# A change to a kernel

A Trainium2 kernel in raw Bass. Each change is traced through the code before it is run; then its result is given, and at the end why.

## The inputs

From the reference program:

~~~python
D_MODEL = 1024
BATCH = 1
SEQ = 256
DEPTH = 2
N_HEADS = 8
HEAD_DIM = D_MODEL // N_HEADS
ROT_DIM = HEAD_DIM // 4
ROPE_THETA = 500000.0
D_FF = ((8 * D_MODEL // 3 + 255) // 256) * 256
MOBA_BLOCK = 256
MOBA_TOPK = 3
MOBA_Q_CHUNK = 64
SB_Q_BLOCK = 128
N_A_LAYERS = DEPTH // 2
N_B_LAYERS = DEPTH - N_A_LAYERS
DEEPNORM_ALPHA = (2.0 * DEPTH) ** 0.25
DEEPNORM_BETA = (8.0 * DEPTH) ** -0.25
LN_EPS = 1e-5
N_SUB = 3
NEG_INF = -1e30
kernel_name = 'yoco_moba_stickbreak_macaron_deepnorm_adaln'
_drawn_inputs = setup_inputs
def setup_inputs(seed: int = 0) -> dict:
    key = jax.random.key(seed)
    ks = jax.random.split(key, 14)
    d, f = D_MODEL, D_FF
    nrm = jax.random.normal
    return {
        'x': nrm(ks[0], (BATCH, SEQ, d), jnp.float32),
        'c': nrm(ks[1], (BATCH, d), jnp.float32),
        'w_ada': nrm(ks[2], (DEPTH, d, 3 * N_SUB * d), jnp.float32) * (0.1 * d ** -0.5),
        'b_ada': nrm(ks[3], (DEPTH, 3 * N_SUB * d), jnp.float32) * 0.01,
        'ln_g': 1.0 + 0.02 * nrm(ks[4], (DEPTH, N_SUB, d), jnp.float32),
        'ln_b': 0.02 * nrm(ks[5], (DEPTH, N_SUB, d), jnp.float32),
        'w_ffn_in': nrm(ks[6], (DEPTH, 2, d, 2 * f), jnp.float32) * d ** -0.5,
        'w_ffn_out': nrm(ks[7], (DEPTH, 2, f, d), jnp.float32) * (f ** -0.5 * DEEPNORM_BETA),
        'w_qkv_a': nrm(ks[8], (N_A_LAYERS, d, 3 * d), jnp.float32) * d ** -0.5,
        'w_q_b': nrm(ks[9], (N_B_LAYERS, d, d), jnp.float32) * d ** -0.5,
        'w_kv_ada': nrm(ks[10], (d, 2 * d), jnp.float32) * (0.1 * d ** -0.5),
        'b_kv_ada': nrm(ks[11], (2 * d,), jnp.float32) * 0.01,
        'w_kv_b': nrm(ks[12], (d, 2 * d), jnp.float32) * d ** -0.5,
        'w_o': nrm(ks[13], (DEPTH, d, d), jnp.float32) * (d ** -0.5 * DEEPNORM_BETA),
    }
def setup_inputs(seed=0):
    import zlib
    import numpy as np
    out = dict(_drawn_inputs(seed))
    spreads = {}
    factors = {'b_ada': 8.0, 'b_kv_ada': 8.0}
    for name, (base, spread) in spreads.items():
        noise = np.random.default_rng([zlib.crc32(name.encode()), seed]).standard_normal(out[name].shape)
        drawn = base * np.exp(spread * noise) if base else spread * noise
        out[name] = __import__('jax').numpy.asarray(drawn.astype(out[name].dtype))
    for name, factor in factors.items():
        out[name] = (out[name] * factor).astype(out[name].dtype)
    return out
~~~

## The kernel

This version passes the check below. Parts that the changes do not touch are left out, as marked.

~~~python
from contextlib import ExitStack
import numpy as np
import concourse.bass as bass
from concourse import mybir
F32 = mybir.dt.float32
F32R = mybir.dt.float32r
BF16 = mybir.dt.bfloat16
ACT = mybir.ActivationFunctionType
ALU = mybir.AluOpType
AX = mybir.AxisListType
P = 128
D = 1024
SEQ = 256
KT = D // P
TT = SEQ // P
HEADS = 8
DH = D // HEADS
ROT = DH // 4
DFF = 2816
STEPS = DFF // 256
LOOPS = (STEPS - 3) // 2
DEPTH = 2
ALPHA = (2.0 * DEPTH) ** 0.25
EPS = 1e-5
SCALE = DH ** -0.5
CH = 2048
RAW = 6
STAGED = 8
SPL = 3
MODS = 9
FFN_CHUNKS = 3 * STEPS
N_FFN = [0] * 4
N_FFN[0] = 0
N_QKV = N_FFN[0] + FFN_CHUNKS
N_WO = [N_QKV + 12, 0]
N_FFN[1] = N_WO[0] + 4
N_KV = N_FFN[1] + FFN_CHUNKS
N_FFN[2] = N_KV + 8
N_Q = N_FFN[2] + FFN_CHUNKS
N_WO[1] = N_Q + 4
N_FFN[3] = N_WO[1] + 4
N_ALL = N_FFN[3] + FFN_CHUNKS
KV = 2
ORDER = [(0, 0), (0, 1), (0, 3), (0, 4), (0, 6), (0, 7), (0, 2), (0, 5),
         (KV, 0), (KV, 1), (1, 0), (1, 1), (0, 8),
         (1, 3), (1, 4), (1, 6), (1, 7), (1, 2), (1, 5), (1, 8)]
UNITS = len(ORDER)
BIAS_AT = [{0: 0, KV: MODS, 1: MODS + 2}[layer] + j for layer, j in ORDER]
def unit(layer, j):
    return ORDER.index((layer, j))
H_OF = [(unit(0, 0), unit(0, 1), None),
        (unit(0, 3), unit(0, 4), 0),
        (unit(0, 6), unit(0, 7), 1),
        (unit(KV, 0), unit(KV, 1), 2),
        (unit(1, 0), unit(1, 1), None),
        (unit(1, 3), unit(1, 4), 3),
        (unit(1, 6), unit(1, 7), 4)]
GATE_OF = [unit(0, 2), unit(0, 5), unit(0, 8), unit(1, 2), unit(1, 5), unit(1, 8)]
def kept(u):
    return sum(v not in GATE_OF for v in range(u + 1))
FIRST_UNIT = [unit(0, 3), unit(KV, 0), unit(1, 3), None]
# ... lines 62 to 70 stand in the diff
H_OF_FFN = [0, 2, 4, 6]
def build(nc, x, c, w_ada, b_ada, ln_g, ln_b, w_ffn_in, w_ffn_out, w_qkv_a, w_q_b,
          w_kv_ada, b_kv_ada, w_kv_b, w_o, consts, out):
    ctx = ExitStack()
    with ctx:
        def sb(name, shape, dt=F32):
            return ctx.enter_context(nc.sbuf_tensor(name, shape, dt))
        def sem(name):
            return ctx.enter_context(nc.semaphore(name))
        raw = sb("raw", [P, RAW, CH])
        w_hi = sb("w_hi", [P, SPL, CH], F32R)
        w_lo = sb("w_lo", [P, SPL, CH], F32R)
        ada = sb("ada", [P, 2, 2, 1024])
        acc = sb("acc", [P, 1024])
        bias0 = sb("bias0", [P, 1024])
        x_sb = sb("x_sb", [P, TT, D])
        hT_hi = sb("hT_hi", [P, KT, SEQ], F32R)
        hT_lo = sb("hT_lo", [P, KT, SEQ], F32R)
        a_hi = sb("a_hi", [P, 2, 2, SEQ], F32R)
        a_lo = sb("a_lo", [P, 2, 2, SEQ], F32R)
        tmp = sb("tmp", [P, 1536])
        h_full = sb("h_full", [P, KT, P])
        gate = sb("gate", [P, D])
        g_row = sb("g_row", [P, D])
        b_row = sb("b_row", [P, D])
        qT = sb("qT", [P, HEADS, SEQ])
        kT = sb("kT", [P, HEADS, SEQ])
        v_sb = sb("v_sb", [P, TT, D])
        cst = sb("cst", [P, C_ALL])
        modT = sb("modT", [P, UNITS, KT])
        coef = sb("coef", [P, len(H_OF), 2, KT])
        rowsT = sb("rowsT", [P, 256])
        cond = sb("cond", [P, 8])
        total = sb("total", [P, TT + 1])
        nmean = sb("nmean", [P, TT])
        sq = sb("sq", [P, TT])
        sd = sb("sd", [P, TT])
        rstd = sb("rstd", [P, TT])
        neg_ones = sb("neg_ones", [P, P])
        zeros = sb("zeros", [P, 512], BF16)
        masks = sb("masks", [P, 3, P], BF16)
        eps_t = sb("eps_t", [P, 1])
        mx = sb("mx", [P, HEADS, 2])
        nmx = sb("nmx", [P, HEADS, 2])
        rs = sb("rs", [P, HEADS, 2])
        rinv = sb("rinv", [P, HEADS, 2])
        lnT = rowsT[:, 0:96].rearrange("p (r n) -> p r n", r=2)
        biasT = rowsT[:, 96:256].rearrange("p (u k) -> p u k", k=KT)
        acc0 = tmp[:, 512:1536]
        ident = cst[:, C_ID:C_ID + P]
        tri = cst[:, C_TRI:C_TRI + P]
        causal = cst[:, C_CAUSAL:C_CAUSAL + P]
        strict = cst[:, C_STRICT:C_STRICT + P]
        keep = cst[:, C_KEEP:C_KEEP + P]
# ... lines 125 to 137 stand in the diff
        gu = [psum[:, 0, :], psum[:, 1, :]]
        misc = [psum[:, 2, :], psum[:, 3, :]]
        misc2 = psum[:, 2:4, :].rearrange("p b n -> p (b n)")
        y = [psum[:, 4 + i, :] for i in range(4)]
        y_tok = [psum[:, 4 + 2 * t:6 + 2 * t, :].rearrange("p b n -> p (b n)") for t in range(TT)]
        tr_bank = [misc, y[0:2]]
        start_bank = [y[2:4], y[0:2]]
        raw_in = [sem(f"raw_in{i}") for i in range(RAW)]
        w_hi_ready = sem("w_hi_ready")
        w_lo_ready = sem("w_lo_ready")
        w_used = sem("w_used")
        ada_in = [sem(f"ada_in{i}") for i in range(2)]
        staged_in = [sem(f"staged_in{i}") for i in range(3)]
        bias_in = sem("bias_in")
        acc_steps = sem("acc_steps")
        unit_out = sem("unit_out")
        mod_ready = sem("mod_ready")
        second_half_kept = sem("second_half_kept")
        masks_ready = sem("masks_ready")
        cst_in = sem("cst_in")
        x_in = sem("x_in")
        c_in = sem("c_in")
        rows_in = sem("rows_in")
        set_up = sem("set_up")
        cond_ready = sem("cond_ready")
        rows_turned = sem("rows_turned")
        rows_ready = sem("rows_ready")
        ln_row_in = sem("ln_row_in")
        turned = sem("turned")
        h_act = sem("h_act")
        h_dve = sem("h_dve")
        h_hi_ready = sem("h_hi_ready")
        h_lo_ready = sem("h_lo_ready")
        coef_ready = sem("coef_ready")
        silu_ready = sem("silu_ready")
        a_ready = sem("a_ready")
        a_hi_ready = sem("a_hi_ready")
        a_lo_ready = sem("a_lo_ready")
        gate_ready = sem("gate_ready")
        kv_tile_done = sem("kv_tile_done")
        y_ready = sem("y_ready")
        dve_step = sem("dve_step")
        mean_ready = sem("mean_ready")
        sq_ready = sem("sq_ready")
        sd_ready = sem("sd_ready")
        xn_ready = sem("xn_ready")
        centre_done = sem("centre_done")
        x_scaled_done = sem("x_scaled_done")
# ... lines 186 to 192 stand in the diff
        exp_done = sem("exp_done")
        prob_ready = sem("prob_ready")
        probT_ready = sem("probT_ready")
        probT_kept = sem("probT_kept")
        pv_ready = sem("pv_ready")
        yT_hi_ready = sem("yT_hi_ready")
        yT_lo_ready = sem("yT_lo_ready")
        z_ready = sem("z_ready")
        abs_done = sem("abs_done")
        expn_done = sem("expn_done")
        ln1p_done = sem("ln1p_done")
        keepsum_ready = sem("keepsum_ready")
        stick_ready = sem("stick_ready")
        weight_ready = sem("weight_ready")
        def bank_of(i):
            return start_bank if i == 0 else tr_bank
        block = ctx.enter_context(nc.Block())
        def rows_by_tile(w):
            return w.rearrange("(k p) n -> p k n", p=P)
        def ada_view(w):
            return w.rearrange("(p k) n -> p k n", k=8)
        def columns_chunk(w, start):
            return [rows_by_tile(w)[:, half * 4:half * 4 + 4, bass.ds(start, 256)] for half in range(2)]
        def inner_chunk(w, start):
            return [rows_by_tile(w)[:, :, bass.ds(start + half * DFF, P)] for half in range(2)]
        def rows_chunk(w, start):
            return [rows_by_tile(w[bass.ds(start + half * P, P), :]) for half in range(2)]
        def staged(m):
            if m < RAW:
                return raw[:, m, :].rearrange("p (k n) -> p k n", k=2), raw_in[m]
            return ada[:, m % 2, :, :], staged_in[m % 2]
        PROJ = ([(N_QKV + i, w_qkv_a[0], 256 * i) for i in range(12)],
                [(N_KV + i, w_kv_b, 256 * i) for i in range(8)],
                [(N_Q + i, w_q_b[0], 256 * i) for i in range(4)])
        taken = {}
        for f in range(4):
            steps = [(1 + 2 * b + i, ((1, 1, 0))) for b in range(LOOPS) for i in range(2)] if FIRST_UNIT[f] is not None else []
            for s, counts in steps + [(STEPS - 2, (2, 1, 1))]:
                for i in range(3):
                    taken[N_FFN[f] + 3 * s + 2 + i] = counts[i]
        for i in range(2, 6):
# ... lines 234 to 236 left out
        @block.sync
        def _(sp):
# ... lines 239 to 258 left out
            def load(n, halves):
# ... lines 260 to 263 left out
                for half, src in enumerate(halves):
                    dst = raw[:, n % RAW, half * (CH // 2):(half + 1) * (CH // 2)]
# ... lines 266 to 272 left out
            def load_ffn(f):
                w_in, w_out, n = w_ffn_in[f // 2, f % 2], w_ffn_out[f // 2, f % 2], N_FFN[f]
                load(n, inner_chunk(w_in, 0))
                load(n + 1, inner_chunk(w_in, P))
                for s in range(1, STEPS):
                    load_step(w_in, w_out, n, s)
                    if f == 0 and s == 2:
                        sp.dma_start(cst[:, P:], consts[:, P:]).then_inc(cst_in, 16)
                load(n + FFN_CHUNKS - 1, rows_chunk(w_out, DFF - 256))
            def load_wo(layer):
                for j in range(4):
                    load(N_WO[layer] + j, rows_chunk(w_o[layer], 256 * j))
            sp.dma_start(cond[:, :], c.rearrange("a (p k) -> p (a k)", k=8)).then_inc(c_in, 16)
            for m in range(STAGED):
                dst, landed = staged(m)
                src = ada_view(w_ada[0])[:, 2 * (m % 4):2 * (m % 4) + 2, D * (m // 4):D * (m // 4 + 1)]
                if m < STAGED - 1:
                    sp.dma_start(dst, src).then_inc(landed, 16)
                else:
                    sp.dma_start(dst[:, 0, :], src[:, 0, :]).then_inc(landed, 16)
                    sp.dma_start(dst[:, 1, :], src[:, 1, :]).then_inc(staged_in[2], 16)
                if m == 3:
                    sp.dma_start(cst[:, 0:P], consts[:, 0:P]).then_inc(cst_in, 16)
            for t in range(TT):
                sp.dma_start(x_sb[:, t, :], x[0, t * P:(t + 1) * P, :]).then_inc(x_in, 16)
            load_ffn(0)
            for n, w, at in PROJ[0]:
                load(n, columns_chunk(w, at))
            load_wo(0)
            load_ffn(1)
            for n, w, at in PROJ[1]:
                load(n, columns_chunk(w, at))
            load_ffn(2)
            for n, w, at in PROJ[2]:
                load(n, columns_chunk(w, at))
            load_wo(1)
            load_ffn(3)
            refill(N_ALL + RAW)
            for t in range(TT):
                for half in range(2):
                    sp.wait_ge(x_ready, 2 * 5 + 2 * t + half + 1)
# ... lines 314 to 319 stand in the diff
                act.wait_ge(raw_in[n % RAW], 32 * (n // RAW + 1) + 16 + 32 * turn)
                if n >= SPL:
                    act.wait_ge(w_used, n + at - SPL + 1)
                nc.scalar.activation(w_hi[:, n % SPL, :], raw[:, n % RAW, :], ACT.Copy).then_inc(w_hi_ready, 1)
            def silu(f, n, s, t, at=0):
                act.wait_ge(w_used, (n + 3 * s - 1 if s else n) + t + 1 + at)
                nc.scalar.activation(silu_t[:, t, :], gu[t][:, 0:SEQ], ACT.Silu).then_inc(silu_ready, 1)
            def inner_hi(f, s, t, turn=0):
                act.wait_ge(a_ready, 2 * STEPS * f + 2 * s + t + 1 + 4 * turn)
                nc.scalar.activation(a_hi[:, s % 2, t, :], a_full[:, t, :], ACT.Copy).then_inc(a_hi_ready, 1)
            def ffn_step(f, n, s, at=0, turn=0):
                for t in range(2):
                    silu(f, n, s, t, at)
                    split_hi(n + 3 * s + 2 + t, at, turn)
                    inner_hi(f, s, t, turn)
                split_hi(n + 3 * s + 4, at, turn)
            def ffn(f):
                first_unit = FIRST_UNIT[f]
                n = N_FFN[f]
                ffn_step(f, n, 0)
                with act.Fori(0, LOOPS) as b:
                    for s in (1, 2):
                        ffn_step(f, n, s, at=6 * b, turn=b)
                    if first_unit is not None:
                        keep_unit(b + first_unit)
                load_ln_rows(NORM_OF_FFN[f])
                ffn_step(f, n, STEPS - 2)
                s = STEPS - 1
                silu(f, n, s, 0)
                split_hi(n + 3 * s + 2)
                inner_hi(f, s, 0)
                silu(f, n, s, 1)
                if f < 3:
                    split_hi(n + 3 * s + 3)
                inner_hi(f, s, 1)
                nc.scalar.preload_act_table(ACT.Sqrt)
                keep_gate(NORM_OF_FFN[f])
            def keep_unit(u, tiles=KT):
                act.wait_ge(unit_out, u + 1)
                for k in range(tiles):
                    src = misc[k // 4][:, (k % 4) * P:(k % 4 + 1) * P]
# ... lines 361 to 396 left out
            def h_hi_pair(i, pair):
                act.wait_ge(h_act if pair < 2 else h_dve, 3 * i + 2 + pair % 2)
                k = 2 * pair
                nc.scalar.activation(hT_hi[:, k:k + 2, P:SEQ], h_fulls[1][:, k:k + 2, :], ACT.Copy)\
# ... lines 401 to 415 left out
            def keep_yT(layer, h):
                act.wait_ge(pv_ready, HEADS * layer + h + 1)
                nc.scalar.activation(hT_hi[:, h, :], gu[h % 2][:, 0:SEQ], ACT.Copy).then_inc(yT_hi_ready, 1)
            nc.scalar.preload_act_table(ACT.Silu)
            for r, w in enumerate((ln_g, ln_b)):
                act.dma_start(tmp[0:48, r * P:(r + 1) * P], w.rearrange("l s (k p) -> (l s k) p", p=P))\
                   .then_inc(rows_in, 16)
            for block_, row, b, first, rows in ((0, 0, b_ada[0], 0, 72), (0, 72, b_kv_ada, 0, 8),
                                                (1, 0, b_kv_ada, 8, 8), (1, 8, b_ada[1], 0, 72)):
                act.dma_start(tmp[row:row + rows, (2 + block_) * P:(3 + block_) * P],
# ... lines 426 to 429 left out
            nc.scalar.activation(rowsT[:, :], misc[1][:, 0:256], ACT.Copy).then_inc(rows_ready, 1)
# ... lines 431 to 440 left out
            for i in range(8):
# ... lines 442 to 447 left out
                nc.scalar.activation((qT, kT)[i // 4][:, 2 * (i % 4):2 * (i % 4) + 2, :],
                                     gu[i % 2].rearrange("p (h t) -> p h t", h=2), ACT.Copy).then_inc(proj_kept, 1)
            nc.scalar.preload_act_table(ACT.Exp)
            def keep_v(i):
                act.wait_ge(w_used, n + 8 + i + 1)
                nc.scalar.activation(v_sb[:, :, 256 * i:256 * i + 256],
                                     gu[i % 2].rearrange("p (t n) -> p t n", t=2), ACT.Copy).then_inc(proj_kept, 1)
# ... lines 455 to 462 left out
            def keep_probT(h):
                act.wait_ge(probT_ready, h + 1)
                nc.scalar.activation(qT[:, h, :], y[2 + h % 2][:, 0:SEQ], ACT.Copy)
                nc.scalar.activation(kT[:, h, 0:P], y[2 + h % 2][:, SEQ:384], ACT.Copy).then_inc(probT_kept, 1)
# ... lines 467 to 489 left out
            for i in range(8):
# ... lines 491 to 500 left out
                if i < 4:
                    nc.scalar.activation(kT[:, 2 * i:2 * i + 2, :], gu[i % 2].rearrange("p (h t) -> p h t", h=2),
                                         ACT.Copy).then_inc(proj_kept, 1)
                else:
                    nc.scalar.activation(v_sb[:, :, 256 * (i - 4):256 * (i - 4) + 256],
                                         gu[i % 2].rearrange("p (t n) -> p t n", t=2), ACT.Copy)\
                      .then_inc(proj_kept, 1)
# ... lines 508 to 524 left out
            for i in range(4):
# ... lines 526 to 533 left out
                nc.scalar.activation(qT[:, 2 * i:2 * i + 2, :], gu[i % 2].rearrange("p (h t) -> p h t", h=2),
                                     ACT.Copy, scale=SCALE).then_inc(proj_kept, 1)
# ... lines 536 to 556 left out
        @block.vector
        def _(dve):
            steps = [0]
            def own(instruction):
                steps[0] += 1
                instruction.then_inc(dve_step, 1)
                dve.wait_ge(dve_step, steps[0])
# ... lines 564 to 567 left out
            def accumulate(u, q, gate_i=None):
# ... lines 569 to 579 left out
                for r in range(2):
# ... lines 581 to 583 left out
                    if q == 0 and r == 0:
                        if gate_i is None:
                            nc.vector.tensor_scalar(sums, src[:, r, :], factor, None, ALU.mult).then_inc(acc_steps, 1)
# ... lines 587 to 592 left out
                    nc.vector.scalar_tensor_tensor(out=sums, in0=src[:, r, :], scalar=factor, in1=base,
                                                   op0=ALU.mult, op1=ALU.add).then_inc(acc_steps, 1)
            def coefficients(i):
# ... lines 596 to 599 left out
                own(nc.vector.tensor_tensor(both, both, biasT[:, BIAS_AT[shift]:BIAS_AT[scale] + 1, :], ALU.add))
# ... lines 601 to 606 left out
                own(nc.vector.scalar_tensor_tensor(out=b, in0=modT[:, scale, :], scalar=1.0, in1=b_t,
                                                   op0=ALU.add, op1=ALU.mult))
                own(nc.vector.tensor_tensor(b, b, modT[:, shift, :], ALU.add))
                nc.vector.scalar_tensor_tensor(out=a, in0=modT[:, scale, :], scalar=1.0, in1=g_t,
                                               op0=ALU.add, op1=ALU.mult).then_inc(coef_ready, 1)
            def inner(f, s, t, turn=0):
                dve.wait_ge(silu_ready, 2 * STEPS * f + 2 * s + t + 1 + 4 * turn)
                nc.vector.tensor_tensor(a_full[:, t, :], gu[t][:, SEQ:2 * SEQ], silu_t[:, t, :], ALU.mult)\
# ... lines 615 to 651 left out
            def h_modulate(i, t, lo_too=False):
                dve.wait_ge(turned, 4 * i + 2 * t + 2)
                dve.wait_ge(coef_ready, i + 1)
                for k in range(KT // 2, KT):
                    last = nc.vector.tensor_scalar(h_fulls[t][:, k, :], bank_of(i)[t][1][:, (k - 4) * P:(k - 3) * P],
                                                   coef[:, i, 0, k:k + 1], coef[:, i, 1, k:k + 1], ALU.mult, ALU.add)
# ... lines 658 to 667 left out
            def h_lo_half(i, half):
                dve.wait_ge(h_hi_ready, 6 * i + half + 1)
                nc.vector.tensor_tensor(hT_lo[:, 4 * half:4 * half + 4, 0:P],
                                        h_fulls[0][:, 4 * half:4 * half + 4, :],
                                        hT_hi[:, 4 * half:4 * half + 4, 0:P].bitcast(F32),
                                        ALU.subtract).then_inc(h_lo_ready, 1)
            def h_lo_pair(i, pair):
                dve.wait_ge(h_hi_ready, 6 * i + 2 + pair + 1)
                k = 2 * pair
                nc.vector.tensor_tensor(hT_lo[:, k:k + 2, P:SEQ], h_fulls[1][:, k:k + 2, :],
                                        hT_hi[:, k:k + 2, P:SEQ].bitcast(F32), ALU.subtract).then_inc(h_lo_ready, 1)
            def residual(t, c0, width, part):
                cols = slice(c0, c0 + width)
                own(nc.vector.tensor_tensor(z[:, t, cols], y_tok[t][:, cols], gate[:, cols], ALU.mult))
                own(nc.vector.scalar_tensor_tensor(out=z[:, t, cols], in0=x_sb[:, t, cols], scalar=ALPHA,
                                                   in1=z[:, t, cols], op0=ALU.mult, op1=ALU.add,
                                                   accum_out=total[:, part:part + 1]))
            def residual_first(i):
# ... lines 686 to 688 left out
                nc.vector.tensor_scalar(nmean[:, 0:1], total[:, 0:1], -1.0 / D, None, ALU.mult).then_inc(mean_ready, 1)
                dve.wait_ge(y_ready, 2 * i + 2)
                residual(1, 0, D // 2, 1)
            def residual_second(i):
                dve.wait_ge(w_used, LAST_CHUNK[i] + 1)
                residual(1, D // 2, D // 2, 2)
                nc.vector.tensor_scalar(nmean[:, 1:2], total[:, 1:2], total[:, 2:3], -1.0 / D, ALU.add, ALU.mult)\
                  .then_inc(mean_ready, 1)
            def normalise(i, t):
                dve.wait_ge(sd_ready, 2 * i + t + 1)
                own(nc.vector.reciprocal(rstd[:, t:t + 1], sd[:, t:t + 1]))
                for half in range(2):
                    part = z[:, t, half * (D // 2):(half + 1) * (D // 2)]
                    nc.vector.tensor_scalar(part, part, nmean[:, t:t + 1], rstd[:, t:t + 1],
                                            ALU.add, ALU.mult).then_inc(xn_ready, 1)
            def x_scaled(i, t):
                dve.wait_ge(ln_row_in, 32 * (i + 1))
                dve.wait_ge(xn_ready, 4 * i + 2 * t + 2)
                nc.vector.tensor_tensor(x_sb[:, t, :], z[:, t, :], g_row[:, :], ALU.mult).then_inc(x_scaled_done, 1)
            def x_shifted(i, t):
                dve.wait_ge(x_scaled_done, 2 * i + t + 1)
                nc.vector.tensor_tensor(x_sb[:, t, :], x_sb[:, t, :], b_row[:, :], ALU.add).then_inc(x_ready, 1)
# ... lines 711 to 723 left out
            def last_norm(i):
                def centred(t):
                    nc.vector.scalar_tensor_tensor(out=x_sb[:, t, :], in0=z[:, t, :], scalar=nmean[:, t:t + 1],
                                                   in1=g_row[:, :], op0=ALU.add, op1=ALU.mult).then_inc(centre_done, 1)
                def scaled(t):
                    dve.wait_ge(sd_ready, 2 * i + t + 1)
                    own(nc.vector.reciprocal(rstd[:, t:t + 1], sd[:, t:t + 1]))
                    dve.wait_ge(centre_done, t + 1)
                    for half in range(2):
                        cols = slice(half * (D // 2), (half + 1) * (D // 2))
                        nc.vector.scalar_tensor_tensor(out=x_sb[:, t, cols], in0=x_sb[:, t, cols],
                                                       scalar=rstd[:, t:t + 1], in1=b_row[:, cols],
                                                       op0=ALU.mult, op1=ALU.add).then_inc(x_ready, 1)
                residual_first(i)
                dve.wait_ge(ln_row_in, 32 * (i + 1))
                dve.wait_ge(mean_ready, 2 * i + 1)
                centred(0)
                residual_second(i)
                dve.wait_ge(mean_ready, 2 * i + 2)
                centred(1)
                scaled(0)
                scaled(1)
            def keep_yT(layer, h):
                dve.wait_ge(yT_hi_ready, HEADS * layer + h + 1)
                nc.vector.tensor_tensor(hT_lo[:, h, :], gu[h % 2][:, 0:SEQ], hT_hi[:, h, :].bitcast(F32),
                                        ALU.subtract).then_inc(yT_lo_ready, 1)
            def keep_second_half(u):
                dve.wait_ge(unit_out, u + 1)
                nc.vector.reduce_sum(modT[:, u, KT // 2:KT], misc[1].rearrange("p (k n) -> p k n", n=P), AX.X)\
                  .then_inc(second_half_kept, 1)
            nc.vector.memset(eps_t[:, :], EPS)
            nc.vector.memset(neg_ones[:, :], -1.0)
            nc.vector.memset(zeros[:, :], 0.0)
            nc.vector.memset(bias0[:, :], 0.0).then_inc(set_up, 1)
            dve.wait_ge(cond_ready, 1)
            for u in range(2):
                for q in range(4):
                    accumulate(u, q)
                    if u == 1 and q == 0:
                        keep_second_half(0)
            keep_second_half(1)
            dve.wait_ge(rows_ready, 1)
            dve.wait_ge(second_half_kept, 2)
            coefficients(0)
            h_modulate(0, 0)
            h_modulate(0, 1)
            h_lo_half(0, 0)
            split_lo(0)
            for pair in range(4):
                if pair == 2:
                    h_lo_half(0, 1)
                h_lo_pair(0, pair)
            split_lo(1)
# ... lines 777 to 798 stand in the diff
                        last = nc.vector.tensor_copy(masks[:, m, :], mask)
                    last.then_inc(masks_ready, 1)
                if 2 <= i < 6:
                    accumulate(GATE_OF[1], i - 2, 1)
            def soft_max(h):
                dve.wait_ge(score_ready, h + 1)
                nc.vector.reduce_max(mx[:, h, 0:1], y[h % 2][:, 0:P], AX.X)
                own(nc.vector.reduce_max(mx[:, h, 1:2], y[h % 2][:, P:384], AX.X))
                nc.vector.tensor_scalar(nmx[:, h, :], mx[:, h, :], -SCALE, None, ALU.mult).then_inc(nmax_ready, 1)
            def soft_scale(h):
                dve.wait_ge(exp_done, h + 1)
                own(nc.vector.reciprocal(rinv[:, h, :], rs[:, h, :]))
# ... lines 811 to 821 stand in the diff
            coefficients(2)
            for h in range(4):
                keep_yT(0, h)
            split_lo(N_WO[0] + 2)
            keep_yT(0, 4)
            keep_yT(0, 5)
            split_lo(N_WO[0] + 3)
            keep_yT(0, 6)
            keep_yT(0, 7)
            split_lo(N_WO[0] + 4)
            norm(1, 2, LAST_CHUNK[1])
            ffn(1, (3,))
            norm(2, 3, LAST_CHUNK[2])
            for i in range(8):
                split_lo(N_KV + i + 2)
                if i == 2:
                    coefficients(4)
                if i == 5:
                    for t in range(TT):
                        h_modulate(4, t)
            h_lo_half(4, 0)
            for pair in range(4):
                if pair == 2:
                    h_lo_half(4, 1)
                h_lo_pair(4, pair)
            ffn(2, (5,))
            norm(3, 5, LAST_CHUNK[3])
            for i in range(3):
                split_lo(N_Q + i + 2)
                if i > 0:
                    accumulate(GATE_OF[4], i - 1, 4)
            def stick_sums(h):
                dve.wait_ge(ln1p_done, h + 1)
                if h >= 2:
                    dve.wait_ge(stick_ready, h - 1)
                own(nc.vector.scalar_tensor_tensor(out=sp_t[:, h % 2, :], in0=y[h % 4][:, 0:384], scalar=0.0,
                                                   in1=stick[:, h % 4, :], op0=ALU.max, op1=ALU.add))
                nc.vector.tensor_tensor(sp_t[:, h % 2, 0:P], sp_t[:, h % 2, 0:P], keep, ALU.mult)
                nc.vector.tensor_tensor(sp_t[:, h % 2, SEQ:384], sp_t[:, h % 2, SEQ:384], keep, ALU.mult)\
                  .then_inc(keepsum_ready, 1)
            for h in range(HEADS + 3):
# ... lines 863 to 879 left out
        @block.tensor
        def _(pe):
# ... lines 882 to 892 left out
            def w_rows(n, j, half):
                at = j * 1024 + half * 512
# ... lines 895 to 907 left out
            def turn_unit(u, sums=acc):
                pe.wait_ge(acc_steps, 8 * u + 8)
                for k in range(KT):
                    last = nc.tensor.transpose(misc[k // 4][:, (k % 4) * P:(k % 4 + 1) * P],
                                               sums[:, k * P:(k + 1) * P], ident)
                last.then_inc(unit_out, 1)
            def spread_gate(i):
                pe.wait_ge(acc_steps, 8 * GATE_OF[i] + 8)
                for half in range(2):
                    last = nc.tensor.matmul(misc[half], neg_ones[:, :], acc[:, half * 512:(half + 1) * 512],
                                            start=True, stop=True)
                last.then_inc(unit_out, 1)
            def columns_out(n, dst, inner=False, at=0, h=None):
                pe.wait_ge(w_lo_ready, n + at + 1)
                for j in range(2):
                    for k in range(KT):
                        if h is not None and j == 0 and k % 2 == 0:
                            pe.wait_ge(h_lo_ready, 6 * h + (2, 3, 5, 6)[k // 2])
                        last = three(dst[:, j * SEQ:(j + 1) * SEQ], w_cols(n, k, j, inner), h_all(k),
# ... lines 927 to 939 left out
            def stay_busy(times):
                for _ in range(times):
                    nc.tensor.matmul(gu[0], zeros[:, 0:P], zeros[:, :], start=True, stop=True)
            def first_pair(n, h, src, ready, inner=False):
# ... lines 944 to 950 left out
                for c in range(2):
                    if c == 1 and n == N_FFN[2]:
                        pe.wait_ge(proj_kept, 20)
                    columns_out(n + c, gu[c], inner, h=None if c else h)
            def add_rows(n, operand, t, first=False, last=False, halves=(0, 1)):
                for j in range(2):
                    hi, lo = operand(j, t)
                    for half in halves:
                        m = w_rows(n, j, half)
                        dst = y[2 * t + half]
# ... lines 961 to 964 left out
            def last_pair(n, operands, waits):
# ... lines 966 to 970 left out
                for half in range(2):
                    for c in range(2):
                        end = add_rows(n + c, operands[c], 1, last=c == 1, halves=(half,))
                        if half == 1:
                            end.then_inc(w_used, 1)
                    if half == 0:
# ... lines 977 to 1006 left out
                pe.wait_ge(mod_ready, kept(GATE_OF[NORM_OF_FFN[f]]))
                spread_gate(NORM_OF_FFN[f])
                last_pair(n + FFN_CHUNKS - 2, (inner(STEPS - 2), inner(STEPS - 1)),
                          (inner_done(f, STEPS - 2), inner_done(f, STEPS - 1)))
            def normed(i):
                return lambda t: (xn_ready, 4 * i + 2 * t + 1)
            def weigh_values(layer, h, first, second):
                if layer == 0:
                    pe.wait_ge(probT_kept, h + 1)
                if h >= 2:
                    pe.wait_ge(yT_lo_ready, HEADS * layer + h - 1)
                nc.tensor.matmul(gu[h % 2][:, 0:SEQ], v_sb[:, 0, h * DH:(h + 1) * DH], first, start=True, stop=False)
                nc.tensor.matmul(gu[h % 2][:, P:SEQ], v_sb[:, 1, h * DH:(h + 1) * DH], second, start=False, stop=True)\
                  .then_inc(pv_ready, 1)
            def heads_pair(j):
                return lambda jj, t: h_tok(2 * j + jj, t)
            def output_rows(layer, j):
                pe.wait_ge(yT_lo_ready, HEADS * layer + 2 * j + 2)
                pe.wait_ge(w_lo_ready, N_WO[layer] + j + 1)
                add_rows(N_WO[layer] + j, heads_pair(j), 0, first=j == 0)
                add_rows(N_WO[layer] + j, heads_pair(j), 1, first=j == 0).then_inc(w_used, 1)
            def output_end(layer):
                last_pair(N_WO[layer] + 2, (heads_pair(2), heads_pair(3)),
                          ((yT_lo_ready, HEADS * layer + 6), (yT_lo_ready, HEADS * layer + 8)))
            pe.wait_ge(set_up, 1)
            pe.wait_ge(cst_in, 16)
            pe.wait_ge(rows_in, 96)
            for r in range(2):
                last = nc.tensor.transpose(misc[1][:, 48 * r:48 * r + 48], tmp[0:48, r * P:(r + 1) * P],
                                           ident[0:48, 0:48])
            for block_ in range(2):
                last = nc.tensor.transpose(misc[1][:, 96 + 80 * block_:176 + 80 * block_],
                                           tmp[0:80, (2 + block_) * P:(3 + block_) * P], ident[0:80, 0:80])
            last.then_inc(rows_turned, 1)
            pe.wait_ge(rows_ready, 1)
            turn_unit(0, acc0)
            stay_busy(START_PRODUCTS[0])
            pe.wait_ge(mod_ready, 1)
            pe.wait_ge(second_half_kept, 1)
            turn_unit(1)
            pe.wait_ge(x_in, 16 * TT)
            turn_tile(x_sb, 0, banks=start_bank)
# ... lines 1049 to 1068 stand in the diff
                    pe.wait_ge(exp_done, h - 1)
                s = y[h % 2]
                nc.tensor.matmul(s[:, 0:P], qT[:, h, 0:P], kT[:, h, 0:P], start=True, stop=False)
                nc.tensor.matmul(s[:, 0:P], ident_b, causal_b, start=False, stop=True)
                nc.tensor.matmul(s[:, P:384], qT[:, h, P:SEQ], kT[:, h, :], start=True, stop=False)
                nc.tensor.matmul(s[:, SEQ:384], ident_b, causal_b, start=False, stop=True).then_inc(score_ready, 1)
            def turn_probs(h):
                pe.wait_ge(prob_ready, h + 1)
                if h >= 2:
                    pe.wait_ge(probT_kept, h - 1)
                for b in range(3):
                    last = nc.tensor.transpose(y[2 + h % 2][:, b * P:(b + 1) * P], prob[:, h % 2, b * P:(b + 1) * P],
                                               ident)
                last.then_inc(probT_ready, 1)
            def values_out(i):
                pe.wait_ge(proj_kept, 8 + i - 1)
                tokens_out(N_QKV + 8 + i, gu[i % 2])
            pe.wait_ge(masks_ready, 1)
# ... lines 1087 to 1094 stand in the diff
            pe.wait_ge(proj_kept, 12)
            for h in range(4):
                weigh_values(0, h, qT[:, h, :], kT[:, h, 0:P])
            spread_gate(1)
            for j in range(2):
                output_rows(0, j)
                for h in (2 * j + 4, 2 * j + 5):
                    weigh_values(0, h, qT[:, h, :], kT[:, h, 0:P])
            output_end(0)
            ffn(1, z, normed(1))
            first_pair(N_KV, 3, z, normed(2))
            for i in range(2, 8):
                if i == 4:
                    pe.wait_ge(x_ready, 2 * 2 + 2)
                    turn_tile(x_sb, 0)
                    turn_tile(x_sb, 1)
                pe.wait_ge(proj_kept, 12 + i - 1)
                if i < 4:
                    columns_out(N_KV + i, gu[i % 2])
                else:
                    tokens_out(N_KV + i, gu[i % 2], signal_first=i == 7)
            pe.wait_ge(proj_kept, 19)
            ffn(2, None, None)
            first_pair(N_Q, 5, z, normed(3))
            def stick_scores(h):
                s = y[h % 4]
                nc.tensor.matmul(s[:, 0:SEQ], kT[:, h, 0:P], qT[:, h, :], start=True, stop=True)
                nc.tensor.matmul(s[:, SEQ:384], kT[:, h, P:SEQ], qT[:, h, P:SEQ], start=False, stop=True,
                                 skip_group_check=True).then_inc(z_ready, 1)
            def stick_log_weights(h):
                pe.wait_ge(keepsum_ready, h + 1)
                s, first, second = y[h % 4], sp_t[:, h % 2, 0:SEQ], sp_t[:, h % 2, SEQ:384]
                for dst, stat, mov in ((s[:, 0:SEQ], tri, first), (s[:, P:SEQ], neg_ones[:, :], second),
                                       (s[:, SEQ:384], tri, second), (s[:, 0:P], ident_b, strict_b),
                                       (s[:, SEQ:384], ident_b, strict_b)):
                    last = nc.tensor.matmul(dst, stat, mov, start=False, stop=True, skip_group_check=True)
                last.then_inc(stick_ready, 1)
            for h in range(HEADS + 3):
                if h == 0:
                    pe.wait_ge(proj_kept, 21)
                    columns_out(N_Q + 2, gu[0])
                if h == 2:
                    pe.wait_ge(proj_kept, 22)
                    columns_out(N_Q + 3, gu[1])
                if h < HEADS:
                    pe.wait_ge(proj_kept, 21 + h // 2)
                    stick_scores(h)
                if 2 <= h <= HEADS + 1:
                    stick_log_weights(h - 2)
                if h == HEADS:
                    spread_gate(4)
                if h >= 3:
                    pe.wait_ge(weight_ready, h - 2)
                    weigh_values(1, h - 3, stick[:, (h - 3) % 4, 0:SEQ], stick[:, (h - 3) % 4, SEQ:384])
            for j in range(2):
                output_rows(1, j)
            output_end(1)
            ffn(3, z, normed(4))
_INS = ["x", "c", "w_ada", "b_ada", "ln_g", "ln_b", "w_ffn_in", "w_ffn_out", "w_qkv_a", "w_q_b",
        "w_kv_ada", "b_kv_ada", "w_kv_b", "w_o"]
def shape_constants():
    row, col = np.arange(P)[:, None], np.arange(P)[None, :]
    a = np.zeros((P, C_ALL), np.float32)
    a[:, C_ID:C_ID + P] = row == col
    a[:, C_TRI:C_TRI + P] = np.where(row >= col, -1.0, 0.0)
    a[:, C_CAUSAL:C_CAUSAL + P] = np.where(col > row, -1e30, 0.0)
    a[:, C_STRICT:C_STRICT + P] = np.where(row >= col, -1e30, 0.0)
    a[:, C_KEEP:C_KEEP + P] = row < col
    half = ROT // 2
    freq = np.power(np.float32(500000.0), -np.arange(half, dtype=np.float32) * np.float32(2.0) / np.float32(ROT))
# ... lines 1165 to 1174 stand in the diff
    from concourse.bass_utils import run_bass_kernel_spmd
    nc = bacc.Bacc("TRN2", target_bir_lowering=False, num_devices=1)
    arrays, args = {}, []
    for name in _INS:
        a = np.ascontiguousarray(inputs[name])
        arrays["in_" + name] = a
        args.append(nc.dram_tensor("in_" + name, a.shape, mybir.dt.from_np(a.dtype), kind="ExternalInput").ap())
    arrays["in_consts"] = shape_constants()
    args.append(nc.dram_tensor("in_consts", (P, C_ALL), F32, kind="ExternalInput").ap())
    args.append(nc.dram_tensor("out", (1, SEQ, D), F32, kind="ExternalOutput").ap())
    build(nc, *args)
    r = run_bass_kernel_spmd(nc, [arrays], core_ids=[0])
    return r.results[0]["out"]
~~~

## The check

Each version is built for the chip and then run in the instruction-level simulator with its race detector on. The run must end, and the outputs must be finite and agree with the reference within bounds. A version can fail by a data race, a semaphore race, a deadlock, NaN or inf, wrong values, a read of memory that it has not written, or a refusal by the build. The simulator fills memory that was never written with NaN and refuses most reads of bytes that still belong to an earlier tile.

## Change 1, to the kernel above

~~~diff
--- before.py
+++ after.py
@@ -62,9 +62,10 @@
 START_PRODUCTS = (24, 24)
 WAIT_PRODUCTS = (13, 6)
 GATE_W = [0.5, 1.0, 0.5, 0.5, 1.0, 0.5]
-C_ID, C_TRI, C_CAUSAL, C_STRICT, C_KEEP, C_COS, C_SIN, C_ROT = (
-    0, 128, 256, 384, 512, 640, 896, 1152)
-C_ALL = 1280
+C_ID, C_TRI, C_CAUSAL, C_STRICT, C_KEEP, C_COS, C_SIN = (
+    0, 128, 256, 384, 512, 640, 896)
+C_ALL = 1152
+SWAPPED = [(i + ROT // 2) % ROT for i in range(ROT)]
 NORM_OF_FFN = [0, 2, 3, 5]
 LAST_CHUNK = [N_FFN[0] + FFN_CHUNKS - 1, N_WO[0] + 3, N_FFN[1] + FFN_CHUNKS - 1,
               N_FFN[2] + FFN_CHUNKS - 1, N_WO[1] + 3, N_FFN[3] + FFN_CHUNKS - 1]
@@ -125,13 +126,12 @@
         ident_b, causal_b, strict_b = (masks[:, i, :] for i in range(3))
         cos_t = cst[0:ROT, C_COS:C_COS + SEQ]
         sin_t = cst[0:ROT, C_SIN:C_SIN + SEQ]
-        rot_m = cst[0:ROT, C_ROT:C_ROT + P]
         silu_t = tmp[:, 0:512].rearrange("p (j t) -> p j t", j=2)
         a_full = tmp[:, 512:1024].rearrange("p (j t) -> p j t", j=2)
         prob = tmp[:, 0:768].rearrange("p (j t) -> p j t", j=2)
         stick = tmp[:, :].rearrange("p (j t) -> p j t", j=4)
         sp_t = h_full[:, 0:6, :].rearrange("p (j k) t -> p j (k t)", j=2)
-        rope_t = tmp[0:ROT, 1024:1536]
+        swapped = [h_full[0:ROT, 0:4, :].rearrange("p k t -> p (k t)"), tmp[0:ROT, 1024:1536]]
         z = qT[:, :, :].rearrange("p (t h) s -> p t (h s)", t=TT)
         h_fulls = [h_full[:, :, :], tmp[:, 0:1024].rearrange("p (k t) -> p k t", k=KT)]
         psum = ctx.enter_context(nc.psum_tensor("psum", [P, 8, 512], F32))
@@ -186,7 +186,8 @@
         x_ready = sem("x_ready")
         out_done = sem("out_done")
         proj_kept = sem("proj_kept")
-        rot_ready = sem("rot_ready")
+        swap_ready = sem("swap_ready")
+        rope_step = sem("rope_step")
         rope_done = sem("rope_done")
         score_ready = sem("score_ready")
         nmax_ready = sem("nmax_ready")
@@ -314,6 +315,22 @@
                     cols = slice(half * (D // 2), (half + 1) * (D // 2))
                     sp.dma_start(out[0, t * P:(t + 1) * P, cols], x_sb[:, t, cols]).then_inc(out_done, 16)
             sp.wait_ge(out_done, 64)
+        @block.gpsimd
+        def _(pool):
+            def rope(i):
+                own_half = (qT, kT)[i // 4][0:ROT, 2 * (i % 4):2 * (i % 4) + 2, :]
+                other = swapped[i % 2].rearrange("p (h t) -> p h t", h=2)
+                two = [ROT, 2, SEQ]
+                pool.wait_ge(swap_ready, i + 1)
+                nc.gpsimd.tensor_tensor(other, other, sin_t.unsqueeze(1).to_broadcast(two), ALU.mult)\
+                  .then_inc(rope_step, 1)
+                nc.gpsimd.tensor_tensor(own_half, own_half, cos_t.unsqueeze(1).to_broadcast(two), ALU.mult)\
+                  .then_inc(rope_step, 1)
+                pool.wait_ge(rope_step, 2 * i + 2)
+                nc.gpsimd.tensor_tensor(own_half, own_half, other, ALU.add).then_inc(rope_done, 1)
+            pool.wait_ge(cst_in, 32)
+            for i in range(8):
+                rope(i)
         @block.scalar
         def _(act):
             def split_hi(n, at=0, turn=0):
@@ -777,22 +794,17 @@
             ffn(0, (1,))
             norm(0, 1, LAST_CHUNK[0])
             n = N_QKV
-            def rope(i):
-                side = (qT, kT)[i // 4][0:ROT, 2 * (i % 4):2 * (i % 4) + 2, :]
-                two = [ROT, 2, SEQ]
-                dve.wait_ge(rot_ready, i + 1)
-                if i:
-                    dve.wait_ge(rope_done, i)
-                own(nc.vector.tensor_tensor(rope_t.rearrange("p (h t) -> p h t", h=2),
-                                            misc[i % 2][0:ROT, :].rearrange("p (h t) -> p h t", h=2),
-                                            sin_t.unsqueeze(1).to_broadcast(two), ALU.mult))
-                own(nc.vector.tensor_tensor(side, side, cos_t.unsqueeze(1).to_broadcast(two), ALU.mult))
-                nc.vector.tensor_tensor(side, side, rope_t.rearrange("p (h t) -> p h t", h=2), ALU.add)\
-                  .then_inc(rope_done, 1)
+            def swap_halves(i):
+                dve.wait_ge(proj_kept, i + 1)
+                if i >= 2:
+                    dve.wait_ge(rope_done, i - 1)
+                nc.vector.stream_shuffle(swapped[i % 2].rearrange("p (h t) -> p h t", h=2),
+                                         (qT, kT)[i // 4][0:ROT, 2 * (i % 4):2 * (i % 4) + 2, :], SWAPPED)\
+                  .then_inc(swap_ready, 1)
             for i in range(8):
                 split_lo(n + i + 2)
                 if i >= 1:
-                    rope(i - 1)
+                    swap_halves(i - 1)
                 if i == 0:
                     dve.wait_ge(cst_in, 32)
                     for m, mask in enumerate((ident, causal, strict)):
@@ -811,11 +823,10 @@
                 nc.vector.tensor_scalar(prob[:, h % 2, 0:P], prob[:, h % 2, 0:P], rinv[:, h, 0:1], None, ALU.mult)
                 nc.vector.tensor_scalar(prob[:, h % 2, P:384], prob[:, h % 2, P:384], rinv[:, h, 1:2], None,
                                         ALU.mult).then_inc(prob_ready, 1)
+            swap_halves(7)
             for i in range(4):
                 soft_max(2 * i)
                 soft_max(2 * i + 1)
-                if i == 0:
-                    rope(7)
                 soft_scale(2 * i)
                 soft_scale(2 * i + 1)
                 split_lo(n + 8 + i + 2)
@@ -1049,20 +1060,10 @@
             turn_tile(x_sb, 1, banks=start_bank)
             stay_busy(START_PRODUCTS[1])
             ffn(0, None, None)
-            def rotate(i):
-                pe.wait_ge(proj_kept, i + 1)
-                if i >= 2:
-                    pe.wait_ge(rope_done, i - 1)
-                nc.tensor.matmul(misc[i % 2], rot_m,
-                                 (qT, kT)[i // 4][0:ROT, 2 * (i % 4):2 * (i % 4) + 2, :].rearrange("p h t -> p (h t)"),
-                                 start=True, stop=True).then_inc(rot_ready, 1)
             first_pair(N_QKV, 1, z, normed(0))
-            pe.wait_ge(cst_in, 32)
-            rotate(0)
             for i in range(2, 8):
                 pe.wait_ge(proj_kept, i - 1)
                 columns_out(N_QKV + i, gu[i % 2])
-                rotate(i - 1)
             def scores(h):
                 pe.wait_ge(rope_done, 4 + h // 2 + 1)
                 if h >= 2:
@@ -1087,8 +1088,6 @@
             for i in range(4):
                 scores(2 * i)
                 scores(2 * i + 1)
-                if i == 0:
-                    rotate(7)
                 values_out(i)
                 turn_probs(2 * i)
                 turn_probs(2 * i + 1)
@@ -1165,10 +1164,7 @@
     angle = np.arange(SEQ, dtype=np.float32)[None, :] * freq.astype(np.float32)[:, None]
     for i in range(2):
         a[i * half:(i + 1) * half, C_COS:C_COS + SEQ] = np.cos(angle)
-        a[i * half:(i + 1) * half, C_SIN:C_SIN + SEQ] = np.sin(angle)
-    for i in range(half):
-        a[i + half, C_ROT + i] = -1.0
-        a[i, C_ROT + i + half] = 1.0
+        a[i * half:(i + 1) * half, C_SIN:C_SIN + SEQ] = np.sin(angle) * (1.0 if i else -1.0)
     return a
 def kernel(**inputs):
     import concourse.bacc as bacc
~~~

### Trace

1. Hunks, in the diff's order.
- Constants: `C_ROT` goes, `C_ALL` falls from 1280 to 1152, and `SWAPPED` is added.
- Views: `rot_m` and `rope_t` go. `swapped` is a pair: `h_full[0:ROT, 0:4, :]` and `tmp[0:ROT, 1024:1536]`.
- Semaphores: `rot_ready` goes; `swap_ready` and `rope_step` come.
- New gpsimd block: `rope(i)` for i = 0..7 on qT or kT, `swapped`, `cst`.
- DVE: `rope` becomes `swap_halves`. Calls 0..6 stay in the projection loop; call 7 moves ahead of `soft_max(0)`.
- PE: `rotate` goes, with its waits on `proj_kept`, `rope_done` and `cst_in` 32; banks `misc[0]` and `misc[1]` lose that use.
- `shape_constants`: the sine rows of the first half turn negative and the rotation matrix goes.

2. Constants. `C_SIN` is 896 and 896 + 256 = 1152 = `C_ALL`. The SBUF tile, the DRAM tensor and the array all use `C_ALL`, so `cst[:, P:]` and `consts[:, P:]` still agree at 1024 columns. `cst` shrinks by 512 bytes per partition and no tensor is added, so no space question arises.

3. Are the values the same? The old matrix had `a[i + half, C_ROT + i] = -1.0`, so output row i < 16 was -x[i+16], and row i + 16 was x[i]. `SWAPPED` is 16..31, 0..15. A swap by 16 is its own inverse, so either reading of the mask's direction gives x[i+16] in row i and x[i] in row i+16. The sign is now in the sine: `(1.0 if i else -1.0)` makes rows 0..15 negative and rows 16..31 positive. Row 3 gives x3·cos − x19·sin and row 19 gives x19·cos + x3·sin, as before. No other printed line uses `sin_t`.

4. Is the shuffle legal? Source `qT[0:32, 2 heads, 256]` and destination `[32, 2, 256]` are both fp32 in SBUF, start at partition 0 and span one 32-partition block; the mask has 32 entries. The Trainium skill's Vector engine page lists STREAM_SHUFFLE as a 32-way permute with an fp32 SBUF rate, at 1×. Merging `k t` of `h_full[0:ROT, 0:4, :]` covers 4·128 contiguous elements, 512, which splits into 2·256. The shapes agree.

5. Are the Pool operands legal? All are SBUF: `swapped`, qT or kT, and `cst`. None is PSUM, which GpSimd cannot touch; the old rope read `misc`, but this one does not. The cosine and sine broadcasts are step-0 reads of [32, 2, 256]. `pool.wait_ge(cst_in, 32)` waits for the full count of the two constant DMAs (16 each), so all constants have landed.

6. Order inside `rope(i)`. The product into `other` and the product into `own_half` touch different buffers. The sum reads both, after `pool.wait_ge(rope_step, 2 * i + 2)`. For i = 0 that is 2, for i = 3 it is 8, for i = 7 it is 16; Pool alone increments, twice per trip, so the count needs both products of this trip. This matters because the skill's Bass page says that same-engine waits are often required. Could the next trip's first product outrun this trip's sum? Trip i+1 uses the other `swapped` slot and another pair of heads, so they share only read-only `cst`.

7. Slot reuse of `swapped`. `swap_halves(i)` for i >= 2 waits `rope_done, i - 1`. At i = 2 the count is 1, so rope(0) has finished with slot 0; at i = 7 it is 6, so rope(5) has finished with slot 1. The sum that increments `rope_done` waited for both products, so no access is left behind. Pool's first access waits `swap_ready, i + 1`, so the shuffle's read of the raw heads also ends before Pool overwrites them.

8. Are the heads written before the shuffle? `dve.wait_ge(proj_kept, i + 1)`: ACT increments once per projection chunk, and chunk i writes exactly the two heads `2 * (i % 4)`. The count i+1 covers it. Rows 32..127 of those heads reach the PE by the chain `proj_kept`, `swap_ready`, `rope_done`.

9. Does slot 0 overwrite a live `h_full`? The earlier readers are the hi and lo splits of h index 1. `h_lo_half` reads `h_fulls[0]` after `h_hi_ready`. The first shuffle needs `proj_kept` 1, and that chunk's product needed `h_lo_ready` up to `6 * h + 6` in `columns_out`, hence every lo split and every hi split before it. The body of `norm` is left out, but this chain does not need it. The next uses of `h_full` are `norm(1, ...)` and later `sp_t`; both come after scores that wait `rope_done` 8. This one is closed by the `h_lo_ready` wait.

10. Slot 1 is `tmp[0:32, 1024:1536]`, the bytes of the old `rope_t`. `silu_t`, `a_full`, `prob` and `h_fulls[1]` all end at or before column 1024. `acc0` belongs to unit 0 only, and `stick` to layer 1, after `rope_done` 8. No overlap in this phase.

11. Removed PE waits. `columns_out(N_QKV + i, gu[i % 2])` keeps its own `proj_kept, i - 1`; at i = 7 that is 6, chunk 5, the last use of `gu[1]`. `values_out(0)` waits 7, chunk 6 in `gu[0]`; `values_out(1)` waits 8, chunk 7 in `gu[1]`. The `cst_in` 32 wait protected `rot_m`; the PE's later read of `tri` is after `masks_ready` 1, which DVE raises after its own `dve.wait_ge(cst_in, 32)`. Covered.

12. `misc` without `rotate`. The next PE write is `spread_gate(1)`, after `proj_kept` 12. The previous readers of `misc` were the modulations of h index 1, finished before the `h_lo_ready` counts the PE already met. No conflict.

13. Can the scores run early? `scores(h)` waits `rope_done, 4 + h // 2 + 1`: h = 0 needs 5, which is q chunk 0 and k chunk 0; h = 7 needs 8. Each is exact. `keep_probT(0)` then overwrites head 0 of qT and kT while Pool may still be on k heads 4 to 7: disjoint bytes.

14. Deadlock by the early `swap_halves(7)`? It needs `proj_kept` 8 and `rope_done` 6. Chunk 7 needs `w_lo_ready` n + 8; DVE has already split up to n + 9 in the loop (i = 7 gives `split_lo(n + 9)`). ACT keeps chunk 7 inside its own `range(8)` loop, before the softmax work. The PE issues chunk 7 before `scores(0)`. Pool's six ropes need only swaps 0..5. ACT's lines 442 to 447 are left out, but nothing printed makes chunk 7 depend on `soft_max`. In the loop, swap i−1 needs chunk i−1, whose lo half was split at least two trips earlier. No cycle.

15. The removed `own` calls reduce `steps[0]` and the increments alike, so later `dve_step` waits still match. The port shared by DVE and GpSimd costs time only.

16. Weighing: no fault was found. The riskiest new access is the DVE shuffle into `h_full` in place of PSUM, closed by the `h_lo_ready` waits behind `proj_kept`; next is Pool's in-place sum, closed by the `rope_step` wait. What remains is a builder rule on the shuffle. The forecast is that the version passes.

Verdict before the run: it passes the check (chance of passing: 88 in 100).

### Result

The version passed the check. It also gave the right result on a Trainium2 chip.

## Why change 1 passed

A near version failed with a data race:

~~~text
RaceCondition: Single-core race (core 0)
WRITE(tmp) without proper synchronization with prior op WRITE(tmp) which is Pool instruction #24, but this WRITE is only synchronized with Pool instructions through #23.
Prior Instruction I-757 :  PL TensorTensor wait:S[swap_ready]>=7 out=[dt.float32@tmp_set:[[1536, 32], [1, 512]]] in=[dt.float32@tmp_set:[[1536, 32], [1, 512]], dt.float32@cst_set+896:[[1152, 32], [0, 2], [1, 256]]] op=AluOpType.mult  update:S[rope_step]++1
[cut]
~~~

From that version to this one:

~~~diff
--- before.py
+++ after.py
@@ -132,5 +132,5 @@
         stick = tmp[:, :].rearrange("p (j t) -> p j t", j=4)
         sp_t = h_full[:, 0:6, :].rearrange("p (j k) t -> p j (k t)", j=2)
-        swapped = [tmp[0:ROT, 0:512], tmp[0:ROT, 1024:1536]]
+        swapped = [h_full[0:ROT, 0:4, :].rearrange("p k t -> p (k t)"), tmp[0:ROT, 1024:1536]]
         z = qT[:, :, :].rearrange("p (t h) s -> p t (h s)", t=TT)
         h_fulls = [h_full[:, :, :], tmp[:, 0:1024].rearrange("p (k t) -> p k t", k=KT)]
~~~

The easiest place to break was the overlap of a late `rope` with the first softmax heads. `scores(0)` waits `rope_done` only to `4 + h // 2 + 1` = 5, so head 0 can proceed while Pool is still in rope(6) or rope(7). DVE passes `swap_halves(7)` before `soft_max(0)`, but that waits `rope_done, i - 1` = 6, which covers rope(5) and no later one.

Softmax probabilities go to `prob = tmp[:, 0:768]`. In the near version slot 0 was `tmp[0:ROT, 0:512]`. Its message names a Pool multiply with `wait:S[swap_ready]>=7`, 32 partitions by 512 columns from the start of `tmp`: the first product of rope(6). The later `tmp` writer is synchronised only through Pool #23, just before it, which fits `rope_done` 6. The message cuts off that writer; likely it is the exponential of head 0 into `prob[:, 0, :]`, whose lines are left out.

Here slot 0 is `h_full[0:ROT, 0:4, :]` and slot 1 is `tmp[0:ROT, 1024:1536]`, both outside `prob`. The old `rope_t` also sat at 1024:1536. The rule comes from the message: a write needs an ordering against an earlier write to the same bytes. Between fp32 writes of two engines in SBUF, disjoint addresses remove the need.

The trace in hindsight. Steps 9 and 10 decided it: together they put both slots outside `prob`, step 10 with `prob` named for slot 1 and step 9 by moving on to `h_full`'s own users. Step 16 ranked the shuffle's early write into `h_full` as riskiest. The near version instead broke at the other end, rope(6) against a later writer of `tmp`, a clash the trace never spelled out for slot 0. Steps 9, 12 and 14 lean on left-out lines (the body of `norm`, other users of `misc`, ACT's projection loop); the result settles for this build that they hide no failure the check detects. It also settles the builder rule on `stream_shuffle` left open in step 16.

To carry over. When elementwise work moves to another engine with its own scratch slots, compare each slot's bytes with the buffers the next phase writes, and count which trip that phase's waits really cover.
